# A change to a kernel

A Trainium2 kernel in raw Bass. Each change is traced through the code before it is run; then its result is given, and at the end why.

## The inputs

From the reference program:

~~~python
D_MODEL = 1024
BATCH = 1
SEQ = 512
DEPTH = 1
CHUNK = 64
EPS = 1e-6
MLA_HEADS = 8
MLA_Q_RANK = 384
MLA_KV_RANK = 256
MLA_NOPE = 64
MLA_ROPE = 32
MLA_V = 64
MLA_QK = MLA_NOPE + MLA_ROPE
ROPE_THETA = 10000.0
Q_BLOCK = 128
RWKV_HEADS = 8
RWKV_HEAD = 64
RWKV_DIM = RWKV_HEADS * RWKV_HEAD
W_LORA = 64
A_LORA = 64
G_LORA = 128
LN_X_EPS = 64e-5
MIX_WIDTH = MLA_HEADS * MLA_V + RWKV_DIM
MLA_COLS = MLA_Q_RANK + MLA_KV_RANK + MLA_ROPE
RWKV_COLS = 3 * RWKV_DIM + W_LORA + A_LORA + G_LORA
IN_COLS = MLA_COLS + RWKV_COLS
MLA_SPLITS = (MLA_Q_RANK, MLA_Q_RANK + MLA_KV_RANK)
RWKV_SPLITS = (RWKV_DIM, 2 * RWKV_DIM, 3 * RWKV_DIM, 3 * RWKV_DIM + W_LORA, 3 * RWKV_DIM + W_LORA + A_LORA)
PEER_HEADS = 8
N_KEYS = 128
N_EXPERTS = N_KEYS * N_KEYS
PEER_DQ = 256
PEER_DHALF = PEER_DQ // 2
PEER_TOPK = 16
TOK_BLOCK = 128
CONV_CH = D_MODEL // 2
CONV_K = 31
CONV_GROUPS = 8
POOL_CH = D_MODEL // 2
POOL_WINDOWS = (2, 4, 8, 16)
N_POOL_GROUPS = len(POOL_WINDOWS)
FFN_K = 3
def setup_inputs(seed=0):
    out = dict(first_inputs(seed))
    for name, value in second_inputs(seed + 1).items():
        if name != "x":
            out[name + "_2"] = value
    return out
def setup_inputs(seed=0):
    import zlib
    import numpy as np
    out = dict(_drawn_inputs(seed))
    spreads = {}
    factors = {'g_cq': 2.83,
     'g_qnorm': 2.874,
     'g_knorm': 3.053,
     'g_attn_out': 9.706,
     'w2': 2.963,
     'a0': 2.846,
     'ln_x_w': 14.013,
     'ln_x_b': 13.756,
     'g_ffn': 8.037,
     'b_ada_2': 8.0,
     'b_dw_a_2': 8.0,
     'ln_a_g_2': 200.0,
     'ln_a_b_2': 200.0,
     'pool_scale_2': 164.107,
     'ln1_b_2': 2.854,
     'b_dw_f_2': 27.502,
     'ln2_b_2': 2.831}
    for name, (base, spread) in spreads.items():
        noise = np.random.default_rng([zlib.crc32(name.encode()), seed]).standard_normal(out[name].shape)
        drawn = base * np.exp(spread * noise) if base else spread * noise
        out[name] = __import__('jax').numpy.asarray(drawn.astype(out[name].dtype))
    for name, factor in factors.items():
        out[name] = (out[name] * factor).astype(out[name].dtype)
    return out
~~~

## The kernel

This version passes the check below. Parts that the changes do not touch are left out, as marked.

~~~python
from contextlib import ExitStack
import numpy as np
import concourse.bass as bass
from concourse import mybir
ALU = mybir.AluOpType
ACT = mybir.ActivationFunctionType
F32 = mybir.dt.float32
I32 = mybir.dt.int32
U32 = mybir.dt.uint32
AX = mybir.AxisListType.X
P = 128
S = 512
NT = S // P
D = 1024
KD = D // P
EPS = 1e-6
LN_EPS = 1e-5
H = 8
DQK = 96
DN = 64
DR = 32
HALF = DR // 2
QR = 384
KVR = 256
MLA_COLS = QR + KVR + DR
RD = 512
RM = RD // P
LN_X_EPS = 64e-5
KAPPA = float(np.exp(-0.5))
LEVELS = 7
NK = 128
TOPK = 16
NSEL = H * TOPK
RING = 8
GRP = 2
CONV_K = 31
POOL = (2, 4, 8, 16)
D_FF = 2816
NF = D_FF // P
ALPHA = 2.0 ** 0.25
CH = 4096
NWR = 3
JOBS = [
    ("hT", 4, 4), ("pm", 4, 4), ("cT", 3, 2), ("q", 4, 4), ("kv", 4, 4), ("qkT", 8, 8),
    ("att", 32, 64), ("pr", 14, 0), ("lora", 12, 0), ("kn", 0, 4), ("bonus", 0, 1),
    ("tok", 4, 8),
    ("inv0", 28, 48), ("inv1", 28, 48), ("chain", 12, 28),
    ("yT", 4, 4), ("wo", 0, 8), ("hT2", 4, 4), ("pq", 8, 8), ("s", 16, 0), ("ada", 12, 0),
    ("modc", 0, 1), ("acc", 4, 12), ("in2", 24, 4), ("ln", 0, 2), ("pw", 0, 8),
    ("yb", 0, 8), ("wout", 4, 12), ("up", 44, 0), ("down", 4, 4), ("end", 0, 0),
]
FIRST_A, FIRST_D = {}, {}
_a = _d = 0
for _name, _na, _nd in JOBS:
    FIRST_A[_name], FIRST_D[_name] = _a, _d
    _a, _d = _a + _na, _d + _nd
def _cols(items):
    at, n = {}, 0
    for name, w in items:
        at[name] = (n, n + w)
        n += w
    return at, n
CONST, NCONST = _cols([("ident", P), ("ones", P), ("zero", P), ("lowrow", P), ("negrow", P),
                       ("level", LEVELS * P), ("strict", P), ("incl", P), ("heads", P), ("head2", 2),
                       ("invfreq", HALF), ("iota", TOPK), ("cnt", 4 * 16), ("mhalf", 1)])
VECS = [("g_mix", 8), ("mu", 14), ("g_cq", 3), ("g_ckv", 2), ("w0", 4), ("a0", 4), ("k_k", 4), ("k_a", 4),
        ("r_k", 4), ("c", 8), ("b_mod", 32), ("w_conv", 4 * CONV_K), ("b_conv", 4), ("ln_a_g", 4),
        ("ln_a_b", 4), ("pool_scale", 8), ("w_ff", 44 * 3), ("b_ff", 44)]
VEC, NVEC = _cols(VECS)
# ... lines 70 to 73 left out
    def put(name, v):
        a, b = CONST[name]
        c[:, a:b] = v
# ... lines 77 to 94 left out
def build(nc, x, pos, cst, vec, row1, gffn, row2, w_in, w_uq, w_uk, w_uv, lora, w_o, w_pq, keys, uv,
          w_ada, w_in2, w_pw, w_pool, w_out, w_up, w_down, out, dbg=None, upto="end", dumps=()):
    with ExitStack() as ctx:
        def sb(name, shape, dt=F32):
            return ctx.enter_context(nc.sbuf_tensor(name, shape, dt))
        X = sb("X", [P, NT, D])
        HN = sb("HN", [P, NT, D])
        HT = sb("HT", [P, KD, S])
        WR = sb("WR", [P, NWR, CH])
        AR = sb("AR", [P, 22784])
        C = sb("C", [P, NCONST])
        V = sb("V", [P, NVEC])
        RW = sb("RW", [P, 2048])
        SC = sb("SC", [P, 1240])
        PA = ctx.enter_context(nc.psum_tensor("PA", [P, 4, 512], F32))
        PD = ctx.enter_context(nc.psum_tensor("PD", [P, 4, 512], F32))
        def cc(name):
            return C[:, CONST[name][0]:CONST[name][1]]
        def vv(name, m=None):
            a, b = VEC[name]
            return V[:, a:b] if m is None else V[:, a + m:a + m + 1]
        def r1(name):
            return RW[:, ROW1[name][0]:ROW1[name][1]]
        def ar(a, n, *dims):
            v = AR[:, a:a + n]
            if len(dims) == 1:
                return v.rearrange("p (a b) -> p a b", a=dims[0])
            if len(dims) == 2:
                return v.rearrange("p (a b c) -> p a b c", a=dims[0], b=dims[1])
            return v
        ident = cc("ident")
        LV = cc("level").rearrange("p (l n) -> p l n", l=LEVELS)
# ... lines 127 to 137 left out
        for nm in names:
            s[nm] = ctx.enter_context(nc.semaphore(nm))
        w_sem = [ctx.enter_context(nc.semaphore(f"w_slot{i}")) for i in range(NWR)]
        uv_full = [ctx.enter_context(nc.semaphore(f"uv_full{i}")) for i in range(RING)]
        n = {nm: 0 for nm in names}
        def tell(ins, name):
            n[name] += 1
            ins.then_inc(s[name], 1)
        ORDER = [j[0] for j in JOBS]
        def upon(phase):
            return ORDER.index(phase) <= ORDER.index(upto)
        QK = ar(0, 6144).rearrange("p (t g d) -> p t g d", t=NT, g=2 * H)
        QKT = ar(6144, 8192, 2 * H)
        VA = ar(14336, 2048, NT)
        CT = ar(16384, 2560, 5)
        PM = ar(18944, 2688, NT)
        PB = ar(18944, 1024, 2)
        PT = ar(19968, 1024, 2)
        RT, KT, VT, LT = (ar(2048 * i, 2048, 4) for i in range(4))
        SG, CS, AT, KK, GT, E1, E2 = (ar(2048 * i, 2048, 4) for i in range(4, 11))
        RAW = ar(18432, 4 * 513, 4)
        VTOK = HT[:, 0:4, :]
        KTOK, BTOK = SG, CS
        MT, CTL, XI, ZI = VT, LT, E1, E2
        def XT(h):
            return HT[:, 4 + h, :] if h < 4 else WR[:, 0, 512 * (h - 4):512 * (h - 4) + 512]
        MATS = [ar(4096, 3072).rearrange("p (m h n) -> p m h n", m=3, h=H),
                ar(18432, 3072).rearrange("p (m h n) -> p m h n", m=3, h=H)]
        FS = [ar(4096 + 3072, 1024, 2), ar(18432 + 3072, 1024, 2)]
        UV = AR[:, 0:RING * 2048].rearrange("p (r n) -> p r n", r=RING)
        QPT = ar(0, 8192, 16)
        SS = [HT[:, 0:4, :].rearrange("p a b -> p (a b)"), HT[:, 4:8, :].rearrange("p a b -> p (a b)"),
              ar(16384, 2048), ar(18432, 2048)]
        CAND = ar(20480, 2048)
        GF = ar(20480, 1024)
        SGA = ar(0, 2048, 4)
        PO = ar(0, 2048, 4)
        YAP = ar(2048, 4 * 542, 4)
        UP = ar(4216, 4 * 528, 4)
        CV = ar(6328, 2048, 4)
        GA = ar(8376, 4096, 8)
        GB = ar(12472, 4096, 8)
        R2 = ar(16600, NROW2)
        MG = HT
        EQ = VT
        SILU = ar(8192, 1024, 8)
        MODROW = ar(9216, 4096)
        FT = ar(0, NF * S, NF)
        HT4 = ar(11264, 4096, 8)
        UR = HN.rearrange("p a b -> p (a b)")[:, 0:4 * 514].rearrange("p (a b) -> p a b", a=4)
        UC = HT[:, 0:4, :]
        sc_at = [0]
        def small(w, dt=F32):
            a = sc_at[0]
            sc_at[0] += w
            assert sc_at[0] <= 1240, sc_at[0]
            v = SC[:, a:a + w]
            return v if dt is F32 else v.bitcast(dt)
        st_a = small(64)
        rsum = small(32)
        nmax = small(32)
        cosb = small(64)
        sinb = small(64)
        bon = small(32)
        fdec = small(16)
        modc = small(32)
        root = small(32)
        t_end = sc_at[0]
        posf = small(4)
        posi = small(4, I32)
        ang = small(64)
        kint = small(64)
        tmid = small(512)
        csil = small(8)
        sc_at[0] = t_end
        s1v = small(256)
        i1u = small(256, U32)
        tpv = small(128)
        tpu = small(128, U32)
        gmx = small(24)
        scr_free = sc_at[0]
        lvl = C[:, CONST["level"][0]:CONST["level"][0] + 1280]
        DG = lvl[:, 0:1024].rearrange("p (r n) -> p r n", r=RING)
        GATE = lvl[:, 1024:1280].rearrange("p (r n) -> p r n", r=2)
        IDX = C[:, CONST["lowrow"][0]:CONST["negrow"][1]].rearrange("p (r n) -> p r n", r=2).bitcast(U32)
        DOT = small(8).rearrange("p (r n) -> p r n", r=4)
        GEL = small(8).rearrange("p (r n) -> p r n", r=4)
        csil2 = small(8)
        ffst = lvl[:, 0:96]
        chunks = []
        def col_chunk(w, c0, w_cols, chan, job, k=KD):
            chunks.append((k * w_cols, w[:, c0:c0 + w_cols].rearrange("(k p) n -> p k n", p=P), k, chan, job))
        col_chunk(w_in, 0, 512, "a", FIRST_A["pm"] + 3)
        col_chunk(w_in, 512, 160, "d", FIRST_D["pm"] + 3)
        col_chunk(w_uq, 0, 768, "d", FIRST_D["q"] + 3, 3)
        chunks.append((1024, w_uk.rearrange("(k p) n -> p k n", p=P), 2, "d", FIRST_D["kv"] + 3))
        chunks.append((1024, w_uv.rearrange("(k p) n -> p k n", p=P), 2, "d", FIRST_D["kv"] + 3))
        for i, w in enumerate((512, 512, 512, 256)):
            col_chunk(w_in, MLA_COLS + 512 * i, w, "a", FIRST_A["pr"] + min(4 * i + 3, 13))
        chunks.append((1024, lora, 1, "a", FIRST_A["chain"] + 11))
# ... lines 238 to 245 left out
        in2_last = [("a", 3), ("d", 3), ("a", 7), ("a", 11), ("a", 15), ("a", 19), ("a", 23)]
        for i, (ch, j) in zip(in2_order, in2_last):
            col_chunk(w_in2, 512 * i, 512, ch, (FIRST_A if ch == "a" else FIRST_D)["in2"] + j)
        chunks.append((4096, w_pw.rearrange("(k p) n -> p k n", p=P), 4, "d", FIRST_D["pw"] + 7))
        chunks.append((1024, w_pool.rearrange("g p n -> p g n"), 4, "d", FIRST_D["yb"] + 7))
        for i in range(2):
# ... lines 252 to 257 left out
        s_down = ctx.enter_context(nc.semaphore("down_chunk"))
        CNUM = {}
# ... lines 260 to 267 left out
        def chunk(pe, number, k=None):
            cols, _, kk, _, _ = chunks[number]
            pe.wait_ge(w_sem[number % NWR], 16 * (number // NWR + 1))
            return WR[:, number % NWR, 0:cols].rearrange("p (k n) -> p k n", k=k or kk)
        block = ctx.enter_context(nc.Block())
        @block.sync
        def _(sp):
# ... lines 275 to 280 left out
            def load(i):
                cols, src, k, _, _ = chunks[i]
                if i >= NWR:
                    _, _, _, chan, job = chunks[i - NWR]
                    if chan == "down":
                        sp.wait_ge(s_down, job + 1)
                    else:
                        sp.wait_ge(s[chan + "_full"], job + 1)
                dst = WR[:, i % NWR, 0:cols]
                if len(src.shape) == 3:
                    dst = dst.rearrange("p (k n) -> p k n", k=k)
                sp.dma_start(dst, src).then_inc(w_sem[i % NWR], 16)
# ... lines 293 to 316 left out
            else:
                sp.wait_ge(s["fin"], 3)
                n_out = 0
                flat = {"X": X, "HN": HN, "HT": HT}
                for nm, a_, b_ in dumps:
                    z = flat[nm][:, :, :].rearrange("p a b -> p (a b)") if nm in flat else {"AR": AR, "SC": SC, "C": C, "RW": RW}[nm]
                    sp.dma_start(dbg[:, n_out:n_out + b_ - a_], z[:, a_:b_]).then_inc(s["out_done"], 16)
                    n_out += b_ - a_
                sp.wait_ge(s["out_done"], 16 * len(dumps))
        @block.tensor
        def _(pe):
            cnt = {"a": 0, "d": 0}
            def bank(chan):
                j = cnt[chan]
                cnt[chan] += 1
                if j >= 4:
                    pe.wait_ge(s[chan + "_free"], j - 3)
                return (PA if chan == "a" else PD)[:, j % 4, :]
            def full(chan, ins):
                ins.then_inc(s[chan + "_full"], 1)
            def transposes(chan, srcs, rows=P, cols=P):
                b = bank(chan)
                for i, src in enumerate(srcs):
                    ins = nc.tensor.transpose(b[0:cols, rows * i:rows * i + rows], src, ident[0:rows, 0:rows])
                full(chan, ins)
            def product(chan, pairs, w=512, rows=P):
                b = bank(chan)[0:rows, 0:w]
                for i, (lhsT, rhs) in enumerate(pairs):
                    ins = nc.tensor.matmul(b, lhsT, rhs, start=(i == 0), stop=(i == len(pairs) - 1))
                full(chan, ins)
            def turn_block(ready, t):
                pe.wait_ge(s[ready], t + 1)
                for i in range(2):
                    transposes("ad"[i], [HN[:, t, P * k:P * k + P] for k in range(4 * i, 4 * i + 4)])
            def turn(ready, count=1):
                for k in range(KD):
                    if k == 0:
                        pe.wait_ge(s[ready], NT * count)
                    transposes("ad"[k % 2], [HN[:, t, P * k:P * k + P] for t in range(NT)])
            pe.wait_ge(s["in_const"], 64)
            turn("xn")
            pe.wait_ge(s["a_free"], FIRST_A["pm"])
            pe.wait_ge(s["d_free"], FIRST_D["pm"])
            if upon("pm"):
                w0_, w1_ = chunk(pe, 0), chunk(pe, 1)
                for t in range(NT):
                    product("a", [(HT[:, k, P * t:P * t + P], w0_[:, k, :]) for k in range(KD)])
                for t in range(NT):
                    product("d", [(HT[:, k, P * t:P * t + P], w1_[:, k, :]) for k in range(KD)], 160)
            if upon("cT"):
                pe.wait_ge(s["cn"], NT)
                for g in range(5):
                    transposes("ad"[g % 2], [PM[:, t, P * g:P * g + P] for t in range(NT)])
                pe.wait_ge(s["a_free"], FIRST_A["q"])
                pe.wait_ge(s["d_free"], FIRST_D["q"])
            if upon("q"):
                uq = chunk(pe, CNUM["uq"])
                for t in range(NT):
                    for half in range(2):
                        product("ad"[half], [(CT[:, k, P * t:P * t + P], uq[:, k, 384 * half:384 * half + 384])
                                             for k in range(3)], 384)
            if upon("kv"):
# ... lines 379 to 388 left out
            if upon("att"):
                units = [(t, h) for t in range(NT) for h in range(H)]
                for u in range(len(units) + 2):
# ... lines 392 to 403 left out
                    if u >= 2:
                        t, h = units[u - 2]
                        pe.wait_ge(s["d_free"], FIRST_D["att"] + (1 if u == 2 else 2 * (u - 2)))
                        product("d", [(PT[:, (u - 2) % 2, P * j:P * j + P], VA[:, j, 64 * h:64 * h + 64])
                                      for j in range(t + 1)], 64)
# ... lines 409 to 490 left out
                def matrices(c):
                    sl = slice(P * c, P * c + P)
                    for left, right in ((KT, KK), (KT, RT), (AT, RT)):
                        for odd in range(2):
                            b = bank("d")
                            o = 64 * odd
                            for q in range(4):
                                ins = nc.tensor.matmul(b[:, P * q:P * q + P], left[o:o + 64, q, sl],
                                                       right[o:o + 64, q, sl], start=True, stop=True)
                            full("d", ins)
# ... lines 501 to 551 left out
            if upon("s"):
# ... lines 553 to 555 left out
                for t in range(NT):
                    for g4 in range(4):
                        b = bank("a")
                        for i in range(4):
                            g = 4 * g4 + i
                            ins = nc.tensor.matmul(b[:, P * i:P * i + P], QPT[:, g, P * t:P * t + P], kw[:, g, :],
                                                   start=True, stop=True)
                        full("a", ins)
            if upon("ada"):
                pe.wait_ge(s["csil"], 8)
                for i in range(12):
                    w = chunk(pe, CNUM["ada"] + i)
                    b = bank("a")
                    for k in range(KD):
                        ins = nc.tensor.matmul(b, SILU[:, k, :], w[:, k, :], start=(k == 0), stop=(k == KD - 1))
                    full("a", ins)
            if upon("modc"):
                pe.wait_ge(s["a_free"], FIRST_A["acc"])
                b = bank("d")
                for i in range(32):
                    ins = nc.tensor.matmul(b[:, i:i + 1], MODROW[0:1, P * i:P * i + P], cc("ones")[0:1, 0:1],
                                           start=True, stop=True)
                full("d", ins)
            if upon("acc"):
                fours = cc("ones")[0:1, :].unsqueeze(1).broadcast_to([1, 4, P])
                for t in range(NT):
                    acc = [bank("d"), bank("d")]
                    for half in range(2):
                        nc.tensor.matmul(acc[half], cc("zero")[0:1, :], fours, start=True, stop=False)
                    with pe.Fori(0, NSEL // RING) as it:
                        for j in range(RING):
                            pe.wait_ge(s["diag"], it * RING + (NSEL * t + j + 1))
                            for half in range(2):
                                ins = nc.tensor.matmul(acc[half], DG[:, j, :],
                                                       UV[:, j, D + 512 * half:D + 512 * half + 512],
                                                       start=False, stop=False)
                            ins.then_inc(s["uv_used"], 1)
                    for half in range(2):
                        full("d", nc.tensor.matmul(acc[half], cc("zero")[0:1, :], fours, start=False,
                                                   stop=True))
                    turn_block("xn3", t)
            if upon("in2"):
                pe.wait_ge(s["a_free"], FIRST_A["in2"])
                pe.wait_ge(s["d_free"], FIRST_D["in2"])
                for i in range(7):
                    w = chunk(pe, CNUM["in2"] + i)
                    for m in range(4):
                        product("d" if i == 1 else "a",
                                [(w[:, k, P * m:P * m + P], HT[:, k, :]) for k in range(KD)])
            if upon("ln"):
                pe.wait_ge(s["conv"], 4)
                product("d", [(cc("ones"), CV[:, m, :]) for m in range(4)])
                pe.wait_ge(s["convsq"], 4)
                product("d", [(cc("ones"), HN[:, m, 0:512]) for m in range(4)])
            if upon("pw"):
                pe.wait_ge(s["silu"], 4)
                w = chunk(pe, CNUM["pw"])
                for m in range(8):
                    product("d", [(w[:, k, P * m:P * m + P], CV[:, k, :]) for k in range(4)])
# ... lines 615 to 617 left out
                for m in range(8):
                    product("d", [(w[:, m // 2, P * (m % 2):P * (m % 2) + P], PO[:, m // 2, :])])
            if upon("wout"):
                pe.wait_ge(s["merged"], 8)
                w = [chunk(pe, CNUM["wout"] + half) for half in range(2)]
                for t in range(NT):
                    for half in range(2):
                        product("d", [(MG[:, k, P * t:P * t + P], w[half][:, k, :]) for k in range(KD)])
                    if t >= 1:
                        turn_block("xn4", t - 1)
                turn_block("xn4", NT - 1)
            if upon("up"):
                pe.wait_ge(s["a_free"], FIRST_A["up"])
                pe.wait_ge(s["d_free"], FIRST_D["up"])
                for i in range(11):
                    w = chunk(pe, CNUM["up"] + i)
                    for m in range(4):
                        product("a", [(w[:, k, P * m:P * m + P], HT4[:, k, :]) for k in range(KD)])
            if upon("down"):
                banks = [[bank("a") for _ in range(NT)], [bank("d") for _ in range(NT)]]
                def down(w, i, kk, t):
                    k = 4 * i + kk
                    for half in range(2):
                        ins = nc.tensor.matmul(banks[half][t], FT[:, k, P * t:P * t + P],
                                               w[:, kk, 512 * half:512 * half + 512],
                                               start=(k == 0), stop=(k == NF - 1))
                        if k == NF - 1:
                            full("ad"[half], ins)
                for i in range(3):
                    w = chunk(pe, CNUM["down"] + i)
# ... lines 648 to 661 left out
        def _(act):
            A = nc.scalar.activation
            def take():
                j = n["a_free"]
                act.wait_ge(s["a_full"], j + 1)
                return PA[:, j % 4, :]
            def link():
                act.wait_ge(s["act"], n["act"])
            def turned(dst, scale=None, bias=None):
                for k in range(0, KD, 2):
                    tell(A(dst[:, k, :], take(), ACT.Identity, scale=scale(k) if scale else 1.0,
                           bias=bias(k) if bias else 0.0), "a_free")
            def turned_block(dst, t, scale, bias):
                b = take()
                for k in range(4):
                    tell(A(dst[:, k, P * t:P * t + P], b[:, P * k:P * k + P], ACT.Identity, scale=scale(k),
                           bias=bias(k)), "a_free" if k == 3 else "act")
            def roots(*tiles):
                for v in tiles:
                    act.wait_ge(s["var"], n["rstd"] + 1)
                    tell(A(v, v, ACT.Sqrt), "rstd")
            def ffv(t):
                return ffst[:, 24 * t + 13:24 * t + 14]
            roots(st_a[:, 0:4])
            act.wait_ge(s["in_const"], 64)
            turned(HT, lambda k: vv("g_mix", k))
            if upon("pm"):
                for t in range(NT):
                    tell(nc.scalar.copy(PM[:, t, 0:512], take()), "a_free")
                act.wait_ge(s["sscan"], 1)
                tell(A(sinb[:, :], ang[:, :], ACT.Sin), "act")
                act.wait_ge(s["sscan"], 2)
                tell(A(cosb[:, :], kint[:, :], ACT.Sin), "act")
            if upon("cT"):
                roots(st_a[:, 8:16])
                for g in (0, 2, 4):
                    sc_ = vv("g_cq", g) if g < 3 else vv("g_ckv", g - 3)
                    tell(A(CT[:, g, :], take(), ACT.Copy, scale=sc_), "a_free")
            if upon("q"):
                for t in range(NT):
# ... lines 702 to 705 left out
            if upon("qkT"):
                roots(*[st_a[:, 16:32]] * NT)
                for g in range(0, 2 * H, 2):
                    tell(nc.scalar.copy(QKT[0:DQK, g, :], take()[0:DQK, :]), "a_free")
            if upon("att"):
                u = 0
                for t in range(NT):
                    for h in range(H):
# ... lines 714 to 716 left out
                        if u >= 2:
                            act.wait_ge(s["d_full"], FIRST_D["att"] + (1 if u == 2 else 2 * u - 4))
                        tell(A(PB[:, u % 2, 0:nk], b[:, 0:nk], ACT.Exp, bias=nmax[:, u:u + 1], scale=DQK ** -0.5,
                               accum_out=rsum[:, u:u + 1]), "probs")
# ... lines 721 to 772 left out
            if upon("yT"):
                roots(*[st_a[:, 16:24]] * NT)
                turned(HT)
            if upon("hT2"):
                roots(st_a[:, 0:4])
                turned(HT)
            if upon("pq"):
                for m in range(0, 16, 2):
# ... lines 781 to 785 left out
            if upon("ada"):
# ... lines 787 to 789 left out
                for k in range(KD):
                    tell(A(SILU[:, k, :], cc("ones"), ACT.Copy, scale=csil2[:, k:k + 1]), "csil")
                for i in range(12):
                    b = take()
                    if i // 2 in (2, 5):
                        g = (0 if i < 6 else 1024) + 512 * (i % 2)
                        tell(nc.scalar.copy(RW[:, g:g + 512], b), "a_free")
                    else:
                        r = i if i < 4 else i - 2
                        tell(nc.scalar.copy(MODROW[0:1, 512 * r:512 * r + 512], b[0:1, :]), "a_free")
            if upon("acc"):
                def gate_exp(t):
                    act.wait_ge(s["topk"], t + 1)
                    tell(A(GATE[:, t % 2, :], GATE[:, t % 2, :], ACT.Exp), "geluv")
                for t in range(NT):
                    gate_exp(t)
                    with act.Fori(0, NSEL // RING) as it:
                        for g in range(RING // GRP):
                            act.wait_ge(s["dots"], it * RING + (NSEL * t + GRP * (g + 1)))
                            A(GEL[:, g, :], DOT[:, g, :], ACT.Gelu).then_inc(s["gelu"], 1)
                    roots(ffv(t))
                    turned_block(HT, t, lambda k: modc[:, 8 + k:9 + k], lambda k: modc[:, k:k + 1])
            if upon("in2"):
                for m in range(4):
                    tell(A(SGA[:, m, :], take(), ACT.Sigmoid), "a_free")
                for m in range(4):
                    tell(nc.scalar.copy(UP[:, m, 16:528], take()), "a_free")
                for m in range(8):
                    tell(A(GA[:, m, :], take(), ACT.Sigmoid), "a_free")
                for m in range(8):
                    tell(A(GB[:, m, :], take(), ACT.Sigmoid), "a_free")
            if upon("ln"):
                roots(HN[:, 0, 512:1024])
                for m in range(4):
                    act.wait_ge(s["silu_in"], m + 1)
                    tell(A(CV[:, m, :], CV[:, m, :], ACT.Silu, scale=vv("ln_a_g", m), bias=vv("ln_a_b", m)), "silu")
            if upon("wout"):
                for t in range(NT + 1):
                    if t < NT:
                        roots(ffv(t), ffv(t))
                    if t >= 1:
                        turned_block(HT4, t - 1, lambda k: modc[:, 24 + k:25 + k], lambda k: modc[:, 16 + k:17 + k])
            if upon("up"):
                for j in range(NF):
                    for i in range(2):
                        b = take()
                        q = 2 * (j % 2) + i
                        act.wait_ge(s["upraw_used"], max(1, 2 * (j - 2) + i + 2))
                        tell(nc.scalar.copy(UR[:, q, 2:514], b), "a_free")
                    if j >= 1:
                        act.wait_ge(s["gelu_in"], j)
# ... lines 841 to 845 left out
            if upon("down"):
                for t in range(NT):
                    tell(nc.scalar.copy(HN[:, t, 0:512], take()), "a_free")
                    roots(ffv(t))
            if dbg is not None:
                act.wait_ge(s["a_free"], n["a_free"])
                tell(act.drain(), "fin")
        @block.vector
        def _(dve):
            tt, ts, stt = nc.vector.tensor_tensor, nc.vector.tensor_scalar, nc.vector.scalar_tensor_tensor
            ttr = nc.vector.tensor_tensor_reduce
            def take():
                j = n["d_free"]
                dve.wait_ge(s["d_full"], j + 1)
                return PD[:, j % 4, :]
            def link(ins=None, name="dve"):
                if ins is not None:
                    tell(ins, name)
                dve.wait_ge(s[name], n[name])
            def rstd(dst, scale, eps):
                w = dst.shape[-1]
                r_, v_ = root[:, 0:w], root[:, 16:16 + w]
                link(ts(v_, dst, scale, eps, ALU.mult, ALU.add))
                tell(nc.vector.tensor_copy(dst, v_), "var")
                dve.wait_ge(s["rstd"], n["var"])
                link(nc.vector.reciprocal(r_, dst))
                link(tt(v_, v_, r_, ALU.mult))
                link(stt(v_, v_, -0.5, r_, ALU.mult, ALU.mult))
                link(stt(dst, v_, 1.5, r_, ALU.add, ALU.mult))
            def turned_block(dst, t, scale, bias):
                b = take()
                for k in range(4, 8):
                    tell(ts(dst[:, k, P * t:P * t + P], b[:, P * (k - 4):P * (k - 4) + P], scale(k), bias(k),
                            ALU.mult, ALU.add), "d_free" if k == 7 else "dve")
            def turned(dst, scale=None, bias=None):
                for k in range(1, KD, 2):
                    b = take()
                    if bias:
                        tell(ts(dst[:, k, :], b, scale(k), bias(k), ALU.mult, ALU.add), "d_free")
                    elif scale:
                        tell(ts(dst[:, k, :], b, scale(k), None, ALU.mult), "d_free")
                    else:
                        tell(nc.vector.tensor_copy(dst[:, k, :], b), "d_free")
            def rms_rows(ready, gain=None):
                for t in range(NT):
                    link(ttr(HN[:, t, :], X[:, t, :], X[:, t, :], 1.0, 0.0, ALU.mult, ALU.add, st_a[:, t:t + 1]))
                rstd(st_a[:, 0:NT], 1.0 / D, EPS)
                for t in range(NT):
                    if gain is None:
                        tell(ts(HN[:, t, :], X[:, t, :], st_a[:, t:t + 1], None, ALU.mult), ready)
                    else:
                        tell(stt(HN[:, t, :], X[:, t, :], st_a[:, t:t + 1], gain, ALU.mult, ALU.mult), ready)
# ... lines 898 to 900 left out
            if upon("pm"):
                TWO_PI = [6.28125, 0.0019350051879882812, 3.0199159819567e-07]
                MAGIC = 12582912.0
# ... lines 904 to 927 left out
            TMP = HN[:, 0:2, :].rearrange("p a b -> p (a b)")
# ... lines 929 to 1082 left out
            def by_chunk(z):
                return z.rearrange("p (c n) -> p c n", c=NT)
            def mask(m_):
                return m_.unsqueeze(1).broadcast_to([P, NT, P])
# ... lines 1087 to 1119 left out
                def matrices(c):
                    for m, mk in enumerate(("strict", "incl", "incl")):
                        for odd in range(2):
                            b = take()
                            tell(tt(MATS[c % 2][:, m, odd:H:2, :], by_chunk(b), mask(cc(mk)), ALU.mult),
                                 "d_free")
# ... lines 1126 to 1170 left out
            if upon("pq"):
                for m in range(1, 16, 2):
                    tell(nc.vector.tensor_copy(QPT[:, m, :], take()), "d_free")
            def top_sixteen(vals, idx, src, width, first, last):
                for g in range(first, last):
                    tell(nc.vector.max(vals[:, 16 * g:16 * g + 8], src[:, width * g:width * g + width]), "dve")
# ... lines 1177 to 1192 left out
            STEPS = 8
            def select(t, step):
                c4 = CAND.rearrange("p (h a b) -> p h a b", h=H, a=TOPK)
                halves = s1v.rearrange("p (h q k) -> p h q k", h=H, q=2)
                pa_, pb_ = i1u[:, 0:128], i1u[:, 128:256]
                acc_ = [SS[t][:, 0:NSEL], SS[t][:, NSEL:2 * NSEL]]
                if step == 0:
                    dve.wait_ge(s["a_free"], FIRST_A["s"] + 4 * t + 4)
                    top_sixteen(s1v, i1u, SS[t], NK, 0, 8)
                elif step == 1:
                    top_sixteen(s1v, i1u, SS[t], NK, 8, 16)
                elif step == 2:
                    for h in range(H):
                        tell(tt(c4[:, h, :, :], halves[:, h, 0, :].unsqueeze(2).broadcast_to([P, TOPK, TOPK]),
                                halves[:, h, 1, :].unsqueeze(1).broadcast_to([P, TOPK, TOPK]), ALU.add), "dve")
                    link()
                elif step == 3:
                    top_sixteen(tpv, tpu, CAND, TOPK * TOPK, 0, 4)
                elif step == 4:
                    top_sixteen(tpv, tpu, CAND, TOPK * TOPK, 4, 8)
                elif step == 5:
                    g3 = GATE[:, t % 2, :].rearrange("p (h k) -> p h k", h=H)
                    p3 = tpv.rearrange("p (h k) -> p h k", h=H)
                    if t >= 2:
                        dve.wait_ge(s["uv_used"], NSEL * (t - 1))
                    link(tt(g3, p3, p3[:, :, 0:1].broadcast_to([P, H, TOPK]), ALU.subtract), "topk")
                    link(nc.vector.tensor_copy(s1v[:, :], i1u[:, :]))
                    tell(ts(pa_, tpu[:, :], 4, None, ALU.logical_shift_right), "dve")
                    link(ts(pb_, tpu[:, :], 15, None, ALU.bitwise_and))
                if step in (6, 7):
                    q = step - 6
                    link(nc.vector.tensor_copy(tpv[:, :], (pa_, pb_)[q]))
                    eq = CAND.rearrange("p (k a) -> p k a", k=NSEL)
                    link(tt(eq, tpv.unsqueeze(2).broadcast_to([P, NSEL, TOPK]),
                            cc("iota").unsqueeze(1).broadcast_to([P, NSEL, TOPK]), ALU.is_equal))
                    for h in range(H):
                        e3 = c4[:, h, :, :]
                        tell(tt(e3, e3, halves[:, h, q, :].unsqueeze(1).broadcast_to([P, TOPK, TOPK]), ALU.mult), "dve")
                    link()
                    link(nc.vector.tensor_reduce(acc_[q], eq, AX, ALU.add))
                if step == 7:
                    link(stt(acc_[0], acc_[0], float(NK), acc_[1], ALU.mult, ALU.add))
                    link(nc.vector.tensor_copy(IDX[:, t % 2, :], acc_[0]), "idx")
            def gates(t):
                dve.wait_ge(s["geluv"], t + 1)
                g3 = GATE[:, t % 2, :].rearrange("p (h k) -> p h k", h=H)
                link(nc.vector.tensor_reduce(gmx[:, 0:8], g3, AX, ALU.add))
                link(nc.vector.reciprocal(gmx[:, 8:16], gmx[:, 0:8]))
                link(tt(g3, g3, gmx[:, 8:16].unsqueeze(2).broadcast_to([P, H, TOPK]), ALU.mult))
            def layer_rows(ready, t, src, dst, gain=None, shift=None):
                st = ffst[:, 24 * t:24 * t + 24]
                for i in range(2):
                    tell(nc.vector.bn_stats(st[:, 6 * i:6 * i + 6], src[:, 512 * i:512 * i + 512]), "dve")
                link()
                link(nc.vector.bn_aggr(st[:, 12:14], st[:, 0:12]))
                rstd(st[:, 13:14], 1.0, LN_EPS)
                if gain is None:
                    tell(ts(dst, src, st[:, 12:13], st[:, 13:14], ALU.subtract, ALU.mult), ready)
                else:
                    link(ts(dst, src, st[:, 12:13], st[:, 13:14], ALU.subtract, ALU.mult))
                    link(tt(dst, dst, gain, ALU.mult))
                    link(tt(dst, dst, shift, ALU.add), ready)
            if upon("modc"):
                if upon("acc"):
                    for step in range(STEPS):
                        select(0, step)
                b = take()
                link(tt(modc[:, :], b[:, 0:32], vv("b_mod"), ALU.add), "d_free")
                for o in (8, 24):
                    link(ts(modc[:, o:o + 8], modc[:, o:o + 8], 1.0, None, ALU.add))
                tell(dve.nop(), "peer_clear")
            if upon("acc"):
                for t in range(NT):
                    gates(t)
                    turns = NSEL // RING
                    cuts = [turns * i // (STEPS + 1) for i in range(STEPS + 2)] if t + 1 < NT else [0, turns]
                    for step, (first, last) in enumerate(zip(cuts[:-1], cuts[1:])):
                        if step > 0:
                            select(t + 1, step - 1)
                        with dve.Fori(first, last) as it:
                            for g in range(RING // GRP + 1):
                                if g < RING // GRP:
                                    for j in range(GRP * g, GRP * g + GRP):
                                        dve.wait_ge(uv_full[j], it * 16 + 16 * (NSEL // RING * t + 1))
                                        ttr(UV[:, j, 0:D], UV[:, j, 0:D], HN[:, t, :], 1.0, 0.0, ALU.mult, ALU.add,
                                            DOT[:, g, j % GRP:j % GRP + 1]).then_inc(s["dots"], 1)
                                if g >= 1:
                                    dve.wait_ge(s["gelu"], it * (RING // GRP) + (NSEL // GRP * t + g))
                                    for j in range(GRP * (g - 1), GRP * g):
                                        sel_ = GATE[:, t % 2, bass.ds(it * RING + j, 1)]
                                        ts(DG[:, j, :], ident, GEL[:, g - 1, j % GRP:j % GRP + 1], sel_,
                                           ALU.mult, ALU.mult).then_inc(s["diag"], 1)
                    for half in range(2):
                        b = take()
                        xs = X[:, t, 512 * half:512 * half + 512]
                        link(tt(xs, xs, b, ALU.add), "d_free")
                    layer_rows("xn3", t, X[:, t, :], HN[:, t, :])
                    turned_block(HT, t, lambda k: modc[:, 8 + k:9 + k], lambda k: modc[:, k:k + 1])
                tell(dve.nop(), "row2free")
            if upon("in2"):
                tell(nc.vector.memset(YAP[:, :, 0:30], 0.0), "bufs")
                link(nc.vector.memset(UP[:, :, 0:16], 0.0), "bufs")
                dve.wait_ge(s["a_free"], FIRST_A["in2"] + 4)
                for m in range(4):
                    b = take()
                    link(tt(YAP[:, m, 30:542], b, SGA[:, m, :], ALU.mult), "d_free")
            if upon("ln"):
                for m in range(4):
                    w = vv("w_conv")[:, CONV_K * m:CONV_K * m + CONV_K]
# ... lines 1302 to 1306 left out
                for m in range(4):
                    ins = stt(CV[:, m, :], b, -1.0 / RD, CV[:, m, :], ALU.mult, ALU.add)
                    if m < 3:
                        tell(ins, "dve")
                    else:
                        tell(ins, "d_free")
                dve.wait_ge(s["d_free"], n["d_free"])
                link()
                dve.wait_ge(s["a_full"], FIRST_A["in2"])
                for m in range(4):
                    tell(tt(HN[:, m, 0:512], CV[:, m, :], CV[:, m, :], ALU.mult), "convsq")
                b = take()
                link(ts(HN[:, 0, 512:1024], b, 1.0 / RD, LN_EPS, ALU.mult, ALU.add), "d_free")
# ... lines 1320 to 1361 left out
                def r2(name):
                    return R2[:, ROW2[name][0]:ROW2[name][1]]
# ... lines 1364 to 1378 left out
                def gated(j):
                    dve.wait_ge(s["ffgelu"], j + 1)
                    v_ = UC[:, 2 * (j % 2), :]
                    link(tt(FT[:, j, :], v_, UC[:, 2 * (j % 2) + 1, :], ALU.mult), "ff")
# ... lines 1383 to 1408 left out
        def _(pool):
            if upon("acc"):
                pool.wait_ge(s["a_full"], FIRST_A["ada"])
                for t in range(NT):
                    pool.wait_ge(s["idx"], t + 1)
                    for i in range(NSEL):
# ... lines 1415 to 1417 left out
                        if turn >= RING:
                            pool.wait_ge(s["uv_used"], turn - RING + 1)
                        nc.gpsimd.indirect_dma_start(
                            UV[:, turn % RING, :], None, uv,
                            bass.IndirectOffsetOnAxis(ap=IDX[:, t % 2, i:i + 1], axis=0),
                        ).then_inc(uv_full[turn % RING], 16)
def kernel(**inputs):
    import numpy as _np
# ... lines 1426 to 1428 left out
    def f(name):
        return _np.asarray(inputs[name])
    def cols(v):
        return _np.ascontiguousarray(_np.asarray(v).reshape(-1, P).T)
    def rows(*vs):
        return _np.ascontiguousarray(_np.broadcast_to(_np.concatenate([_np.asarray(v).reshape(-1) for v in vs])[None], (P, sum(_np.asarray(v).size for v in vs))))
# ... lines 1435 to 1459 left out
    args = [nc.dram_tensor(k, v.shape, _mybir.dt.from_np(v.dtype), kind="ExternalInput").ap()
            for k, v in arrays.items()]
    out = nc.dram_tensor("out_0", (S, D), F32, kind="ExternalOutput").ap()
# ... lines 1463 to 1466 left out
~~~

## The check

Each version is built for the chip and then run in the instruction-level simulator with its race detector on. The run must end, and the outputs must be finite and agree with the reference within bounds. A version can fail by a data race, a semaphore race, a deadlock, NaN or inf, wrong values, a read of memory that it has not written, or a refusal by the build. The simulator fills memory that was never written with NaN and refuses most reads of bytes that still belong to an earlier tile.

## Change 1, to the kernel above

~~~diff
--- before.py
+++ after.py
@@ -38,6 +38,9 @@
 D_FF = 2816
 NF = D_FF // P
 ALPHA = 2.0 ** 0.25
+TURNS = NSEL // RING
+NORM_AT, TURN_AT = 2, 4
+SELECT_AT = (3, 5, 7, 8, 10, 11, 13, 14)
 CH = 4096
 NWR = 3
 JOBS = [
@@ -46,7 +49,7 @@
     ("tok", 4, 8),
     ("inv0", 28, 48), ("inv1", 28, 48), ("chain", 12, 28),
     ("yT", 4, 4), ("wo", 0, 8), ("hT2", 4, 4), ("pq", 8, 8), ("s", 16, 0), ("ada", 12, 0),
-    ("modc", 0, 1), ("acc", 4, 12), ("in2", 24, 4), ("ln", 0, 2), ("pw", 0, 8),
+    ("modc", 0, 1), ("acc", 8, 8), ("in2", 24, 4), ("ln", 0, 2), ("pw", 0, 8),
     ("yb", 0, 8), ("wout", 4, 12), ("up", 44, 0), ("down", 4, 4), ("end", 0, 0),
 ]
 FIRST_A, FIRST_D = {}, {}
@@ -223,7 +226,7 @@
         DOT = small(8).rearrange("p (r n) -> p r n", r=4)
         GEL = small(8).rearrange("p (r n) -> p r n", r=4)
         csil2 = small(8)
-        ffst = lvl[:, 0:96]
+        ffst = small(14 * NT)
         chunks = []
         def col_chunk(w, c0, w_cols, chan, job, k=KD):
             chunks.append((k * w_cols, w[:, c0:c0 + w_cols].rearrange("(k p) n -> p k n", p=P), k, chan, job))
@@ -344,10 +347,10 @@
                 for i, (lhsT, rhs) in enumerate(pairs):
                     ins = nc.tensor.matmul(b, lhsT, rhs, start=(i == 0), stop=(i == len(pairs) - 1))
                 full(chan, ins)
-            def turn_block(ready, t):
+            def turn_block(ready, t, chans):
                 pe.wait_ge(s[ready], t + 1)
                 for i in range(2):
-                    transposes("ad"[i], [HN[:, t, P * k:P * k + P] for k in range(4 * i, 4 * i + 4)])
+                    transposes(chans[i], [HN[:, t, P * k:P * k + P] for k in range(4 * i, 4 * i + 4)])
             def turn(ready, count=1):
                 for k in range(KD):
                     if k == 0:
@@ -582,18 +585,21 @@
                     acc = [bank("d"), bank("d")]
                     for half in range(2):
                         nc.tensor.matmul(acc[half], cc("zero")[0:1, :], fours, start=True, stop=False)
-                    with pe.Fori(0, NSEL // RING) as it:
-                        for j in range(RING):
-                            pe.wait_ge(s["diag"], it * RING + (NSEL * t + j + 1))
-                            for half in range(2):
-                                ins = nc.tensor.matmul(acc[half], DG[:, j, :],
-                                                       UV[:, j, D + 512 * half:D + 512 * half + 512],
-                                                       start=False, stop=False)
-                            ins.then_inc(s["uv_used"], 1)
+                    for first, last in ((0, TURN_AT), (TURN_AT, TURNS)):
+                        if first > 0 and t > 0:
+                            turn_block("xn3", t - 1, "aa")
+                        with pe.Fori(first, last) as it:
+                            for j in range(RING):
+                                pe.wait_ge(s["diag"], it * RING + (NSEL * t + j + 1))
+                                for half in range(2):
+                                    ins = nc.tensor.matmul(acc[half], DG[:, j, :],
+                                                           UV[:, j, D + 512 * half:D + 512 * half + 512],
+                                                           start=False, stop=False)
+                                ins.then_inc(s["uv_used"], 1)
                     for half in range(2):
                         full("d", nc.tensor.matmul(acc[half], cc("zero")[0:1, :], fours, start=False,
                                                    stop=True))
-                    turn_block("xn3", t)
+                turn_block("xn3", NT - 1, "aa")
             if upon("in2"):
                 pe.wait_ge(s["a_free"], FIRST_A["in2"])
                 pe.wait_ge(s["d_free"], FIRST_D["in2"])
@@ -624,8 +630,8 @@
                     for half in range(2):
                         product("d", [(MG[:, k, P * t:P * t + P], w[half][:, k, :]) for k in range(KD)])
                     if t >= 1:
-                        turn_block("xn4", t - 1)
-                turn_block("xn4", NT - 1)
+                        turn_block("xn4", t - 1, "ad")
+                turn_block("xn4", NT - 1, "ad")
             if upon("up"):
                 pe.wait_ge(s["a_free"], FIRST_A["up"])
                 pe.wait_ge(s["d_free"], FIRST_D["up"])
@@ -671,17 +677,18 @@
                 for k in range(0, KD, 2):
                     tell(A(dst[:, k, :], take(), ACT.Identity, scale=scale(k) if scale else 1.0,
                            bias=bias(k) if bias else 0.0), "a_free")
-            def turned_block(dst, t, scale, bias):
+            def turned_block(dst, t, k0, scale, bias):
                 b = take()
-                for k in range(4):
-                    tell(A(dst[:, k, P * t:P * t + P], b[:, P * k:P * k + P], ACT.Identity, scale=scale(k),
-                           bias=bias(k)), "a_free" if k == 3 else "act")
+                for i in range(4):
+                    k = k0 + i
+                    tell(A(dst[:, k, P * t:P * t + P], b[:, P * i:P * i + P], ACT.Identity, scale=scale(k),
+                           bias=bias(k)), "a_free" if i == 3 else "act")
             def roots(*tiles):
                 for v in tiles:
                     act.wait_ge(s["var"], n["rstd"] + 1)
                     tell(A(v, v, ACT.Sqrt), "rstd")
             def ffv(t):
-                return ffst[:, 24 * t + 13:24 * t + 14]
+                return ffst[:, 14 * t + 13:14 * t + 14]
             roots(st_a[:, 0:4])
             act.wait_ge(s["in_const"], 64)
             turned(HT, lambda k: vv("g_mix", k))
@@ -801,14 +808,22 @@
                 def gate_exp(t):
                     act.wait_ge(s["topk"], t + 1)
                     tell(A(GATE[:, t % 2, :], GATE[:, t % 2, :], ACT.Exp), "geluv")
+                def turned_both(t):
+                    for k0 in (0, 4):
+                        turned_block(HT, t, k0, lambda k: modc[:, 8 + k:9 + k], lambda k: modc[:, k:k + 1])
                 for t in range(NT):
                     gate_exp(t)
-                    with act.Fori(0, NSEL // RING) as it:
-                        for g in range(RING // GRP):
-                            act.wait_ge(s["dots"], it * RING + (NSEL * t + GRP * (g + 1)))
-                            A(GEL[:, g, :], DOT[:, g, :], ACT.Gelu).then_inc(s["gelu"], 1)
-                    roots(ffv(t))
-                    turned_block(HT, t, lambda k: modc[:, 8 + k:9 + k], lambda k: modc[:, k:k + 1])
+                    for first, last in ((0, NORM_AT), (NORM_AT, TURN_AT), (TURN_AT, TURNS)):
+                        if first == NORM_AT and t > 0:
+                            roots(ffv(t - 1))
+                        if first == TURN_AT and t > 0:
+                            turned_both(t - 1)
+                        with act.Fori(first, last) as it:
+                            for g in range(RING // GRP):
+                                act.wait_ge(s["dots"], it * RING + (NSEL * t + GRP * (g + 1)))
+                                A(GEL[:, g, :], DOT[:, g, :], ACT.Gelu).then_inc(s["gelu"], 1)
+                roots(ffv(NT - 1))
+                turned_both(NT - 1)
             if upon("in2"):
                 for m in range(4):
                     tell(A(SGA[:, m, :], take(), ACT.Sigmoid), "a_free")
@@ -828,7 +843,7 @@
                     if t < NT:
                         roots(ffv(t), ffv(t))
                     if t >= 1:
-                        turned_block(HT4, t - 1, lambda k: modc[:, 24 + k:25 + k], lambda k: modc[:, 16 + k:17 + k])
+                        turned_block(HT4, t - 1, 0, lambda k: modc[:, 24 + k:25 + k], lambda k: modc[:, 16 + k:17 + k])
             if upon("up"):
                 for j in range(NF):
                     for i in range(2):
@@ -1240,7 +1255,7 @@
                 link(nc.vector.reciprocal(gmx[:, 8:16], gmx[:, 0:8]))
                 link(tt(g3, g3, gmx[:, 8:16].unsqueeze(2).broadcast_to([P, H, TOPK]), ALU.mult))
             def layer_rows(ready, t, src, dst, gain=None, shift=None):
-                st = ffst[:, 24 * t:24 * t + 24]
+                st = ffst[:, 14 * t:14 * t + 14]
                 for i in range(2):
                     tell(nc.vector.bn_stats(st[:, 6 * i:6 * i + 6], src[:, 512 * i:512 * i + 512]), "dve")
                 link()
@@ -1264,11 +1279,12 @@
             if upon("acc"):
                 for t in range(NT):
                     gates(t)
-                    turns = NSEL // RING
-                    cuts = [turns * i // (STEPS + 1) for i in range(STEPS + 2)] if t + 1 < NT else [0, turns]
-                    for step, (first, last) in enumerate(zip(cuts[:-1], cuts[1:])):
-                        if step > 0:
-                            select(t + 1, step - 1)
+                    cuts = (0, NORM_AT) + (SELECT_AT if t + 1 < NT else ()) + (TURNS,)
+                    for first, last in zip(cuts[:-1], cuts[1:]):
+                        if first == NORM_AT and t > 0:
+                            layer_rows("xn3", t - 1, X[:, t - 1, :], HN[:, t - 1, :])
+                        if first in SELECT_AT:
+                            select(t + 1, SELECT_AT.index(first))
                         with dve.Fori(first, last) as it:
                             for g in range(RING // GRP + 1):
                                 if g < RING // GRP:
@@ -1286,8 +1302,7 @@
                         b = take()
                         xs = X[:, t, 512 * half:512 * half + 512]
                         link(tt(xs, xs, b, ALU.add), "d_free")
-                    layer_rows("xn3", t, X[:, t, :], HN[:, t, :])
-                    turned_block(HT, t, lambda k: modc[:, 8 + k:9 + k], lambda k: modc[:, k:k + 1])
+                layer_rows("xn3", NT - 1, X[:, NT - 1, :], HN[:, NT - 1, :])
                 tell(dve.nop(), "row2free")
             if upon("in2"):
                 tell(nc.vector.memset(YAP[:, :, 0:30], 0.0), "bufs")
~~~

### Trace

1. Hunks in order.
 - Constants TURNS = 16, NORM_AT = 2, TURN_AT = 4 and SELECT_AT are added.
 - JOBS "acc" goes from (4, 12) to (8, 8), which moves FIRST_A and FIRST_D of later phases.
 - `ffst` moves from `lvl[:, 0:96]` to `small(56)` in SC.
 - PE `turn_block` takes its channels. In acc it becomes "aa" and runs for t-1 between turns 4 and after, with a final call for row 3. In wout it is "ad".
 - ACT `turned_block` takes `k0`, and `ffv` uses stride 14. ACT's acc loop is cut at 2 and 4, with `roots` and `turned_both` for t-1.
 - DVE `layer_rows` uses stride 14 and is called for t-1 at turn 2. New cuts place the selects, and DVE's `turned_block` is gone from acc.

2. SC space. The first block is 64+32+32+64+64+32+16+32+32 = 368. Then s1v makes 624, i1u 880, tpv 1008, tpu 1136, gmx 1160, DOT 1168, GEL 1176, csil2 1184 and ffst 1240. The assertion is `sc_at[0] <= 1240`, so it holds exactly. The early overlay (posf to csil) ends at 368+656 = 1024, below 1184. The largest ffst column is 14*3+13 = 55, inside 56, and bn_stats fills 0:12 and bn_aggr 12:14. `ffv(t)` and `st[:, 13:14]` name the same column.

3. Was the move needed? The old `lvl[:, 0:96]` lies in DG slot 0. With `layer_rows(t-1)` now between turns 1 and 2, PE may still read DG slot 0. The new home removes that conflict.

4. Job counts. In acc, PE takes "d" banks 2 per t = 8. It takes "a" banks 2 for each of t = 1, 2, 3 plus 2 at the end = 8. ACT frees 2 per `turned_both`, over four calls = 8, and DVE frees 2 per t = 8. The table agrees. Later starts move by +4 and -4, so bank numbers mod 4 are unchanged. The wout counts stay 4 and 12, and the DVE `turned_block` definition that serves k 4..7 from "d" is kept.

5. PSUM banks. With F = FIRST_D["acc"], t uses F+2t and F+2t+1. For t=1 the waits are d_free >= F-1 and F. For t=2 they are F+1 and F+2, met by DVE's two adds after t=0. While DVE reads the banks of t, PE opens the other two. The interleaved transposes write PA, while the open groups lie in PD. The Trainium skill's PSUM page limits the bit clear to the bank written, so the partial sums survive. "a" banks are reused only after `a_free` reaches j-3.

6. Could the new order deadlock? At t=0 there are no extra calls: ACT loops 0..2, 2..4, 4..16 and PE 0..4, 4..16. DVE runs cuts 0, 2, 3, 5, 7, 8, 10, 11, 13, 14, 16, with select steps 0..7 at 3..14. At t=1, ACT serves turns 0 and 1, then waits `var`. DVE finishes turns 0 and 1, whose gelu waits ACT has met, then in `rstd` raises var and waits rstd. ACT answers and goes on to turns 2 and 3. DVE raises xn3 to 1, then goes on.
 PE consumes turns 0..3 and waits xn3 >= 1, already on its way. It transposes twice, ACT takes both banks, and then turn 4's gelu follows. DVE at turn 4 may wait for gelu, but PE's transposes need nothing from turn 4. Pool's gathers for turn 4 need only uv_used of turn 3, which PE raised before its transposes. No cycle exists. At t=3 the cuts are (0, 2, 16), and 0 and 2 are not in SELECT_AT. After t=3, `layer_rows(3)`, `roots(ffv(3))`, `turn_block(3)` and `turned_both(3)` pair up.

7. Loop arithmetic. `it` runs over absolute turns, so `it * RING + (NSEL * t + j + 1)` at t=1, turn 4, j=0 gives 32+128+1 = 161, right after the first four turns raised diag to 160. DVE's gelu wait at turn 2, g=1 is 8+64+1 = 73, and ACT has raised 72 before it. The last turn at t=3 gives 120+384+8 = 512 for diag.

8. HT writes against scores. SS[0] and SS[1] occupy HT, SS[2] and SS[3] sit in AR. `turned_both(0)` writes HT columns 0..127 during t=1. Could a select still read HT? select(1) ran during t=0, and during t=1 DVE runs select(2) on AR 16384. ACT reaches the write through a_full, from PE after xn3, from DVE after select(1)'s linked ends. That order is closed. The modc values come before it on the same chain.

9. HN rows. `layer_rows(t-1)` writes HN[:, t-1] while the dot products read HN[:, t], a different row. The last reads of row t-1 were counted in dots, ACT waited on them, and DVE waited on gelu. X[:, t-1] was written with `link`. PE reads HN[:, t-1] after xn3. The next overwrite of HN is convsq, behind `dve.wait_ge(s["a_full"], FIRST_A["in2"])`, which now covers all 8 transposes.

10. GATE and IDX. select(t+1) step 5 waits uv_used >= NSEL*t, met when PE ended t-1. gate_exp(t+1) now comes straight after ACT's last gelu of t, on the other half of GATE, after topk. IDX of parity t+1 is rewritten at turn 14 of t, when all gathers of t-1 have landed and been used.

11. Removed DVE `turned_block`. What did its take order? It made DVE wait for the transposes before `row2free` and the memsets. `row2free` lets R2 (AR from 16600) load. Its old users SS[2], SS[3] and CAND were last touched in select(2) and select(3), with links. The only DVE work still in flight at the nop is the HN write. The SP side of that load is left out. The memsets hit UV slots 1 to 3, last read by PE before the closing matmuls, and DVE took both acc banks through d_full before them. ACT's SGA write follows in2 products, after PE waited d_free. No order is lost.

12. HT readers in in2. Now ACT writes all eight k. PE waits `s["a_free"], FIRST_A["in2"]`, where the raise sits on the fourth ACTIVATE of each block. The Trainium skill's TensorE page calls ACT strict FIFO, and all producers lie on that one queue. The operands are the kinds ACT may take: PSUM in, SBUF out, [P,1] scale and bias. `roots` in wout still runs twice per row, and `turned_block(HT4, t - 1, 0, ...)` matches the new signature.

13. Ring reuse. DOT, GEL, DG and UV keep the same per-turn handshake, and splitting the Fori loops adds no path around it. The left-out constants, top_sixteen and kernel parts are not judged. `scr_free` at 1160 has no printed use.

14. Weighing. No printed line shows a fault. The riskiest new access is ACT writing HT during t=1, while half of HT had held SS[1]. It is closed by the xn3, a_full chain and by select(2) reading AR. Second is SC filling to exactly 1240, which the assertion admits. The forecast is that the version passes, with remaining doubt on unseen lines.

Verdict before the run: it passes the check (chance of passing: 90 in 100).

### Result

The version passed the check.

## Why change 1 passed

A near version failed with a data race:

~~~text
RaceCondition: Single-core race (core 0)
WRITE(C) without proper synchronization with prior op READ(C) which is PE instruction #2308, but this WRITE is only synchronized with PE instructions through #2306.
Prior Instruction I-3089 :  PE Matmult out=[dt.float32@PD_set+1536:[[2048, 128], [1, 512]]] in=[dt.float32@AR_set+1536:[[22784, 128], [1, 512]], dt.float32@C_set+640:[[2019, 128], [1, 128]]] start_tensor_calc=False stop_tensor_calc=False tile_size=(128, 128) tile_position=(0, 0)  update:S[uv_used]++1
Current Instruction I-8694 : DVE BNStats out=[dt.float32@C_set+640:[[2019, 128], [1, 6]]] in=[dt.float32@X_set:[[4096, 128], [1, 512]]]  update:S[dve]++1
~~~

From that version to this one:

~~~diff
--- before.py
+++ after.py
@@ -227,5 +227,5 @@
         GEL = small(8).rearrange("p (r n) -> p r n", r=4)
         csil2 = small(8)
-        ffst = lvl[:, 0:96]
+        ffst = small(14 * NT)
         chunks = []
         def col_chunk(w, c0, w_cols, chan, job, k=KD):
@@ -689,5 +689,5 @@
                     tell(A(v, v, ACT.Sqrt), "rstd")
             def ffv(t):
-                return ffst[:, 24 * t + 13:24 * t + 14]
+                return ffst[:, 14 * t + 13:14 * t + 14]
             roots(st_a[:, 0:4])
             act.wait_ge(s["in_const"], 64)
@@ -1256,5 +1256,5 @@
                 link(tt(g3, g3, gmx[:, 8:16].unsqueeze(2).broadcast_to([P, H, TOPK]), ALU.mult))
             def layer_rows(ready, t, src, dst, gain=None, shift=None):
-                st = ffst[:, 24 * t:24 * t + 24]
+                st = ffst[:, 14 * t:14 * t + 14]
                 for i in range(2):
                     tell(nc.vector.bn_stats(st[:, 6 * i:6 * i + 6], src[:, 512 * i:512 * i + 512]), "dve")
~~~

The layer norm of row t-1 now runs on DVE between turns 1 and 2 of token block t, while PE may still be multiplying from the DG ring. The place most likely to break is its scratch. `ffst = small(14 * NT)` puts that scratch in SC columns 1184 to 1239, which PE never reads.

The near version kept `ffst = lvl[:, 0:96]`. `level` starts at column 640 of C, and DG slot 0 covers 640 to 767. The message names the DVE BNStats write at `C_set+640` and the PE matmul reading `C_set+640` with 128 columns. It says DVE is ordered with PE only through #2306, while the read is #2308. The output `PD_set+1536` and input `AR_set+1536` fit the second half of the slot 0 product, likely turn 1 of t=1. At that point DVE learns of PE's progress only through Pool's `uv_used` waits and `uv_full`, which lag by one ring.

The kernel before the change had the same overlap, but `layer_rows` came after both `take()` calls for the accumulators. PE's closing matmuls raise that count, so every DG read was over. The rule, from message and code, is that a write needs a wait covering another engine's last read of the same bytes.

On a chip. No chip run of this version is shown, and a pass in the simulator leaves that open.

The trace in hindsight. Step 3 decided it: it found that the old scratch lies in DG slot 0, which PE may still read, and that the new home removes the conflict. Step 2's sum, exactly 1240, recounts correctly.

Step 11 is false in "The memsets hit UV slots 1 to 3". They start at AR 2048, 2590, 3132 and 3674 for YAP and at 4216, 4744, 5272 and 5800 for UP, so they touch slots 1 and 2 only. Its ordering argument still holds. That step's view of the R2 load rested partly on SP lines left out and an unprinted size. The pass settles in the simulator the doubts about SC space, deadlock and the HT overlay.

To carry over. When a block of work is moved from after an accumulation to inside its loop, check each scratch buffer it writes for overlap with rings that another engine still reads, and which wait covered the overlap at the old position.
